# A change to a kernel

A Trainium2 kernel in raw Bass. Each change is traced through the code before it is run; then its result is given, and at the end why.

## The inputs

From the reference program:

~~~python
D_MODEL = 1024
BATCH = 1
SEQ = 1024
DEPTH = 1
D_MIX = D_MODEL
D_REC = D_MIX // 2
N_REC_BLOCKS = 8
REC_BLOCK = D_REC // N_REC_BLOCKS
CONV_WIDTH = 4
RGLRU_C = 8.0
D_ATT = D_MIX - D_REC
HEAD_DIM = 64
N_HEADS = D_ATT // HEAD_DIM
Q_BLOCK = 128
D_IN_PROJ = 2 * D_REC + 3 * D_ATT + N_HEADS
N_EXPERTS = 32
TOP_K = 4
D_EXPERT = D_MODEL
SWIGLU_LIMIT = 7.0
SWIGLU_ALPHA = 1.702
EXPERT_BLOCK = 128
EPS = 1e-6
kernel_name = "hybrid_rglru_fox_moe_layer"
_drawn_inputs = setup_inputs
def setup_inputs(seed: int = 0) -> dict:
    key = jax.random.key(seed)
    ks = jax.random.split(key, 24)
    f32 = jnp.float32
    L = DEPTH
    def nrm(k, shape, scale):
        return jax.random.normal(k, shape, f32) * scale
    a0 = jax.random.uniform(ks[9], (L, D_REC), f32, 0.9, 0.999)
    sig = a0 ** (1.0 / RGLRU_C)
    rg_lambda = jnp.log(sig) - jnp.log1p(-sig)
    return {
        "x": nrm(ks[0], (BATCH, SEQ, D_MODEL), 1.0),
        "ln1_w": 1.0 + nrm(ks[1], (L, D_MODEL), 0.02),
        "w_in": nrm(ks[2], (L, D_MODEL, D_IN_PROJ), D_MODEL ** -0.5),
        "conv_w": nrm(ks[3], (L, CONV_WIDTH, D_REC), CONV_WIDTH ** -0.5),
        "conv_b": nrm(ks[4], (L, D_REC), 0.02),
        "w_rg_a": nrm(ks[5], (L, N_REC_BLOCKS, REC_BLOCK, REC_BLOCK), REC_BLOCK ** -0.5),
        "b_rg_a": nrm(ks[6], (L, D_REC), 0.02),
        "w_rg_i": nrm(ks[7], (L, N_REC_BLOCKS, REC_BLOCK, REC_BLOCK), REC_BLOCK ** -0.5),
        "b_rg_i": nrm(ks[8], (L, D_REC), 0.02),
        "rg_lambda": rg_lambda,
        "b_forget": jax.random.uniform(ks[10], (L, N_HEADS), f32, 1.0, 4.0),
        "q_norm_w": 1.0 + nrm(ks[11], (L, HEAD_DIM), 0.02),
        "k_norm_w": 1.0 + nrm(ks[12], (L, HEAD_DIM), 0.02),
        "rec_out_norm_w": 1.0 + nrm(ks[13], (L, D_REC), 0.02),
        "attn_out_norm_w": 1.0 + nrm(ks[14], (L, D_ATT), 0.02),
        "w_out": nrm(ks[15], (L, D_MIX, D_MODEL), D_MIX ** -0.5),
        "ln2_w": 1.0 + nrm(ks[16], (L, D_MODEL), 0.02),
        "w_router": nrm(ks[17], (L, D_MODEL, N_EXPERTS), D_MODEL ** -0.5),
        "b_router": nrm(ks[18], (L, N_EXPERTS), 0.01),
        "w_gate_up": nrm(ks[19], (L, N_EXPERTS, D_MODEL, 2 * D_EXPERT), D_MODEL ** -0.5),
        "b_gate_up": nrm(ks[20], (L, N_EXPERTS, 2 * D_EXPERT), 0.02),
        "w_down": nrm(ks[21], (L, N_EXPERTS, D_EXPERT, D_MODEL), D_EXPERT ** -0.5),
        "b_down": nrm(ks[22], (L, N_EXPERTS, D_MODEL), 0.02),
    }
def setup_inputs(seed=0):
    import zlib
    import numpy as np
    out = dict(_drawn_inputs(seed))
    spreads = {}
    factors = {'b_rg_a': 4.714,
     'b_rg_i': 4.983,
     'q_norm_w': 2.759,
     'k_norm_w': 2.759,
     'b_gate_up': 6.825,
     'b_down': 7.832}
    for name, (base, spread) in spreads.items():
        noise = np.random.default_rng([zlib.crc32(name.encode()), seed]).standard_normal(out[name].shape)
        drawn = base * np.exp(spread * noise) if base else spread * noise
        out[name] = __import__('jax').numpy.asarray(drawn.astype(out[name].dtype))
    for name, factor in factors.items():
        out[name] = (out[name] * factor).astype(out[name].dtype)
    return out
~~~

## The kernel

This version passes the check below. Parts that the changes do not touch are left out, as marked.

~~~python
from contextlib import ExitStack
import concourse.bass as bass
from concourse import mybir
P = 128
D = 1024
S = 1024
T = S // P
KT = D // P
DR = 512
CT = DR // P
H, HD = 8, 64
TAPS = 4
E_, TOPK = 32, 4
CHUNK = 256
NB = CHUNK // P
WIDTHS = (256, 192, 176, 160, 144, 128, 112, 96)
NV = len(WIDTHS)
ITEMS = E_ + TOPK * S // CHUNK
# ... lines 19 to 24 left out
AX = mybir.AxisListType
KIB = 1024
# ... lines 27 to 30 left out
        self.eng, self.sem, self.n = eng, sem, 0
# ... lines 32 to 35 left out
def stage_a(nc, m, a):
    with ExitStack() as ctx:
        def at(name, shape, dt, off):
            return nc.alloc_sbuf_tensor_at("A_" + name, shape, dt, offset=m.base + off)
        def sem(name):
            m.done_sems.append(nc.alloc_semaphore(name="A_" + name))
            return m.done_sems[-1]
        def psum(name, shape):
            return ctx.enter_context(nc.psum_tensor("A_" + name, shape, F32))
# ... lines 45 to 48 left out
        w_st = [at(f"w_st{i}", [P, KT, P], F32, o + 4 * KIB * i) for i in range(3)]
        w_hi = [at(f"w_hi{i}", [P, KT, P], F32R, o + 4 * KIB * (3 + i)) for i in range(2)]
        w_lo = [at(f"w_lo{i}", [P, KT, P], F32R, o + 4 * KIB * (5 + i)) for i in range(2)]
# ... lines 52 to 93 left out
        w_in_s = [sem(f"w_in{i}") for i in range(3)]
# ... lines 95 to 128 left out
        def _(pool):
            for row, src in ((0, a.ln1_w[0]), (8, a.conv_w[0].rearrange("t c -> (t c)")), (24, a.conv_b[0]),
# ... lines 131 to 133 left out
                pool.dma_start(prm_rows[row:row + n, :], src.rearrange("(k p) -> k p", p=P)).then_inc(prm_in, 16)
            for row, src in ((40, a.q_norm_w), (41, a.k_norm_w)):
                for half in range(2):
                    pool.dma_start(prm_rows[row:row + 1, half * HD:(half + 1) * HD], src).then_inc(prm_in, 16)
# ... lines 138 to 163 left out
        def _(act):
            step = Chain(act, act_step)
            def split_hi(n):
                act.wait_ge(w_in_s[n % 3], 16 * (n // 3 + 1))
                if n < 16:
                    if n >= 2:
                        act.wait_ge(proj_s, n - 1)
                    act.activation(w_hi[n % 2][:], w_st[n % 3][:], ACT.Copy).then_inc(whi_s, 1)
                else:
                    if n == 16:
                        act.wait_ge(rec_s, CT)
                    act.activation(v_hi[:, :, (n - 16) * P:(n - 15) * P], w_st[n % 3][:], ACT.Copy).then_inc(whi_s, 1)
# ... lines 176 to 186 left out
            for g in range(2 * KT):
                k, half = g // 2, g % 2
                act.wait_ge(turned, g + 1)
                act.activation(h_hi[:, k, half * 512:(half + 1) * 512], p_in[g % 2][:, 0, :], ACT.Copy,
                               scale=ln1[:, k:k + 1]).then_inc(h_hi_s, 1)
            act.wait_ge(lam_abs, 1)
            act.activation(zexp[:, 0:CT], zabs[:, 0:CT], ACT.Exp, scale=-1.0).then_inc(lam_exp, 1)
            act.wait_ge(lam_one, 1)
            act.activation(zlog[:, 0:CT], zone[:, 0:CT], ACT.Ln).then_inc(lam_log, 1)
            act.activation(wf_hi[:], wf_st[:], ACT.Copy).then_inc(fhi_s, 1)
            for n in range(16):
# ... lines 198 to 201 left out
                if n < 8 and n % 2 == 0:
# ... lines 203 to 205 left out
                    act.activation(u_pad[:, TAPS - 1:TAPS - 1 + S], pin, ACT.Copy).then_inc(u_s, 1)
                elif n < 8:
# ... lines 208 to 218 left out
                    act.activation(rgate[:], rgate[:], ACT.Tanh, scale=decay_pos[:, c:c + 1]).then_inc(tanh_s, 1)
                    act.wait_ge(var_s, c + 1)
                    act.activation(denom[:], denom[:], ACT.Sqrt).then_inc(sqrt_s, 1)
                else:
# ... lines 223 to 227 left out
                    act.activation(m.qk[:, j, :], pin, ACT.Copy).then_inc(qk_s, 1)
# ... lines 229 to 235 left out
            for t in range(T):
                act.wait_ge(v_mm, t + 1)
                act.activation(m.v[:, t, :], p_in[(t // 2) % 2][:, t % 2, :], ACT.Copy).then_inc(v_act, 1)
            act.wait_ge(lam_abs, 2)
            act.activation(zexp, zabs, ACT.Exp, scale=-1.0).then_inc(lam_exp, 1)
# ... lines 241 to 243 left out
        def _(dve):
            step = Chain(dve, dve_step)
            def split_lo(n):
# ... lines 247 to 249 left out
                dve.tensor_tensor(lo, w_st[n % 3][:], f32(hi), ALU.subtract).then_inc(wlo_s, 1)
            def log1p_exp(w, turn):
                e, one, diff, mask, log = (q[:, 0:w] for q in (zexp, zone, zdiff, zmask, zlog))
                dve.wait_ge(lam_exp, turn)
                dve.tensor_scalar(one, e, 1.0, None, ALU.add).then_inc(lam_one, 1)
# ... lines 255 to 300 left out
            for n in range(16):
                split_lo(n + 2)
                c = n // 2
                if n < 8 and n % 2 == 0:
                    dve.wait_ge(u_s, c + 1)
                    for tap in range(TAPS):
                        src = u_pad[:, tap:tap + S]
# ... lines 308 to 348 left out
        def _(pe):
# ... lines 350 to 356 left out
            pe.transpose(p_g[1][:, 1, 0:50], prm_rows[0:50, :], m.ident[0:50, 0:50]).then_inc(prm_mm, 1)
# ... lines 358 to 428 left out
def stage_b(nc, m, a):
    with ExitStack() as ctx:
        def at(name, shape, dt, off):
            return nc.alloc_sbuf_tensor_at("B_" + name, shape, dt, offset=m.base + off)
        def sem(name):
            return ctx.enter_context(nc.semaphore("B_" + name))
# ... lines 435 to 516 left out
        def _(act):
            for n in range(NS):
# ... lines 519 to 523 left out
                if n % 2 == 0:
# ... lines 525 to 527 left out
                    act.activation(probs_t[n % 2][:, 0:L], p_t[:, 0:L], ACT.Copy).then_inc(turn_act, 1)
                if n in WO_AT:
                    k = WO_AT[n]
                    act.wait_ge(wo_in, 16 * (k + 1))
                    act.activation(m.wo_hi[:, k, :], wo_st[:], ACT.Copy).then_inc(wo_hi_s, 1)
        @block.vector
        def _(dve):
# ... lines 535 to 537 left out
            for g in range(2 * H):
# ... lines 539 to 542 left out
                dve.tensor_tensor_scan(out=c_key[:, h, half * 512:(half + 1) * 512], data0=ones[:],
                                       data1=p_s[g % 2][:, 0:512],
                                       initial=(c_key[:, h, 511:512] if half else 0.0),
                                       op0=ALU.mult, op1=ALU.add).then_inc(cs_s, 1)
            def subtract(n):
# ... lines 548 to 552 left out
                dve.tensor_tensor_reduce(out=scores[n % 3][:, 0:L], in0=p_s[n % 2][:, 0:L], in1=c_key[:, h, 0:L],
                                         scale=1.0, scalar=-3.0e38, op0=ALU.subtract, op1=ALU.max,
# ... lines 555 to 582 left out
def stage_c(nc, m, a):
    with ExitStack() as ctx:
        def at(name, shape, dt, off):
            return nc.alloc_sbuf_tensor_at("C_" + name, shape, dt, offset=m.base + off)
        def sem(name):
            return ctx.enter_context(nc.semaphore("C_" + name))
# ... lines 589 to 616 left out
        def _(sp):
            sp.dma_start(ln2_row[:], a.ln2_w[0:1, :].to_broadcast([P, D])).then_inc(in_s, 16)
            sp.dma_start(w_router[:], a.w_router[0].rearrange("(k p) n -> p k n", p=P)).then_inc(in_s, 16)
            sp.dma_start(br_row[:], a.b_router[0:1, :].to_broadcast([P, E_])).then_inc(in_s, 16)
# ... lines 621 to 635 left out
        def _(act):
# ... lines 637 to 648 left out
            for g in range(CT):
                act.wait_ge(rec_n, g + 1)
                act.activation(mix_hi[:, g, :], m.rec[:, g, :], ACT.Copy).then_inc(mix_hi_s, 1)
            for g in range(2 * CT):
                c, half = g % CT, g // CT
                act.wait_ge(turned, g + 1)
                act.activation(mix_hi[:, CT + c, half * 512:(half + 1) * 512], p_m[g % 2][:], ACT.Copy,
                               scale=att_w[:, c:c + 1]).then_inc(mix_hi_s, 1)
            for t in range(T):
# ... lines 658 to 670 left out
                act.activation(h2t[t % 2][:, 0:4, :].rearrange("p k n -> p (k n)"), p_m[0][:], ACT.Copy).then_inc(h2t_s, 1)
                act.activation(h2t[t % 2][:, 4:8, :].rearrange("p k n -> p (k n)"), p_m[1][:], ACT.Copy).then_inc(h2t_s, 1)
        @block.vector
        def _(dve):
# ... lines 675 to 700 left out
            def logits(t):
                dve.wait_ge(log_mm, t + 1)
                dve.tensor_tensor(m.logits[:, t, :], p_l[:], br_row[:], ALU.add).then_inc(log_s, 1)
            for t in range(T):
# ... lines 705 to 708 left out
                dve.tensor_tensor(x2[t % 2][:], p_o[t % 2][:], x_res[t % 2][:], ALU.add).then_inc(x2_s, 1)
# ... lines 710 to 719 left out
        def _(pe):
# ... lines 721 to 750 left out
            def turn(t):
# ... lines 752 to 756 left out
                for k in range(KT):
                    ins = pe.transpose(p_m[k // 4][:, (k % 4) * P:(k % 4 + 1) * P], h2[t % 2][:, k * P:(k + 1) * P],
                                       m.ident[:])
# ... lines 760 to 778 left out
def stage_d(nc, m, a):
    NI = ITEMS + 1
    SLOTB = NB * NI
# ... lines 782 to 788 stand in the diff
                n *= s_
            off = place[0]
            place[0] += -(-n // 64) * 64
            assert place[0] <= 186 * KIB
            return nc.alloc_sbuf_tensor_at("D_" + name, shape, dt, offset=m.base + off)
        def sem(name):
            return ctx.enter_context(nc.semaphore("D_" + name))
        top8, idx8 = at("top8", [P, T, 8], F32), at("idx8", [P, T, 8], U32)
        idx_f, ex, esum = at("idx_f", [P, TK], F32), at("ex", [P, T, TOPK], F32), at("esum", [P, T], F32)
        iota_e, iota_lo, iota_hi = at("iota_e", [P, E_], F32), at("iota_lo", [P, P], F32), at("iota_hi", [P, SLOTB], F32)
        row_no = at("row_no", [P, TK], F32)
        picked = at("picked", [P, TK, E_], F32)
        chosen, chosen_b = at("chosen", [P, T, E_], F32), at("chosen_b", [P, T, E_], BF16)
        tri, ones_b = at("tri", [P, P], BF16), at("ones_b", [P, P], BF16)
        cnt, full, rem, part = (at(n, [P, E_], F32) for n in ("cnt", "full", "rem", "part"))
        base_full, jump, full_rows = (at(n, [P, E_], F32) for n in ("base_full", "jump", "full_rows"))
        limit = at("limit", [P, NV + 1], F32)
        over = at("over", [P, NV + 1, E_], F32)
        kind, share, upto, start = (at(n, [P, NV, E_], F32) for n in ("kind", "share", "upto", "start"))
        ones_f = at("ones_f", [P, NV * E_], F32)
        item_no, eid, eid_i = at("item_no", [P, 1], F32), at("eid", [P, 1], F32), at("eid_i", [P, 1], I32)
        past_full = at("past_full", [P, T, E_], F32)
        place_in, slot_of = at("place_in", [P, T, E_], F32), at("slot_of", [P, TK, E_], F32)
# ... lines 812 to 815 left out
        bgu_rows, bd_rows = at("bgu_rows", [E_, 2 * D], F32), at("bd_rows", [E_, D], F32)
        p_pos = ctx.enter_context(nc.psum_tensor("D_p_pos", [P, T, E_], F32))
        p_cnt = ctx.enter_context(nc.psum_tensor("D_p_cnt", [P, E_], F32))
        p_tab = ctx.enter_context(nc.psum_tensor("D_p_tab", [P, 2, SLOTB], F32))
        p_b = ctx.enter_context(nc.psum_tensor("D_p_b", [P, 32, E_], F32))
        p_eid = ctx.enter_context(nc.psum_tensor("D_p_eid", [P, P], F32))
        dve_step, pool_step = sem("dve_step"), sem("pool_step")
# ... lines 823 to 834 stand in the diff
            for ap, pattern, base, mult in ((iota_e, [[1, E_]], 0, 0), (iota_lo, [[1, P]], 0, 0),
                                            (iota_hi, [[1, SLOTB]], 0, 0), (row_no, [[P, T], [S, TOPK]], 1, 1),
                                            (item_no, [[0, 1]], 0, 1), (limit, [[-16, NV + 1]], WIDTHS[1] + 16, 0)):
                step(pool.iota(ap[:], pattern=pattern, base=base, channel_multiplier=mult,
                               allow_small_or_imprecise_dtypes=True))
            step(pool.memset(ones_b[:], 1.0))
            step(pool.affine_select(out=tri[:], in_=ones_b[:], compare_op=ALU.is_gt, fill=0.0, base=0,
                                    pattern=[[1, P]], channel_multiplier=-1))
            step(pool.memset(limit[:, NV:NV + 1], 0.0))
# ... lines 844 to 846 left out
        def _(act):
# ... lines 848 to 850 left out
            act.activation(m.bias[:], p_b[:, 0:24, :].rearrange("p j e -> p e j"), ACT.Copy).then_inc(bias_s, 1)
        @block.vector
        def _(dve):
# ... lines 854 to 861 left out
            step(dve.tensor_tensor(picked[:], iota_e[:].unsqueeze(1).to_broadcast([P, TK, E_]),
                                   idx_f[:].unsqueeze(2).to_broadcast([P, TK, E_]), ALU.is_equal))
            step(dve.tensor_reduce(chosen[:], picked[:].rearrange("p (t k) e -> p t e k", k=TOPK), AX.X, ALU.add))
            dve.tensor_copy(chosen_b[:], chosen[:]).then_inc(chosen_s, 1)
            dve.wait_ge(ex_s, 1)
            step(dve.tensor_reduce(esum[:], ex[:], AX.X, ALU.add))
# ... lines 868 to 872 left out
            for q in range(2, S // CHUNK + 1):
                step(dve.tensor_scalar(part[:], cnt[:], float(q * CHUNK), None, ALU.is_ge))
                step(dve.tensor_tensor(full[:], full[:], part[:], ALU.add))
            step(dve.tensor_scalar(full_rows[:], full[:], float(CHUNK), None, ALU.mult))
            step(dve.tensor_tensor(rem[:], cnt[:], full_rows[:], ALU.subtract))
            step(dve.tensor_tensor(over[:], rem[:].unsqueeze(1).to_broadcast([P, NV + 1, E_]),
                                   limit[:].unsqueeze(2).to_broadcast([P, NV + 1, E_]), ALU.is_gt))
            step(dve.tensor_tensor(kind[:], over[:, 1:NV + 1, :], over[:, 0:NV, :], ALU.subtract))
            step(dve.tensor_copy(share[:], kind[:]))
            step(dve.tensor_tensor(share[:, 0, :], share[:, 0, :], full[:], ALU.add))
# ... lines 883 to 888 stand in the diff
            step(dve.tensor_tensor(start[:], start[:], kind[:], ALU.mult))
            step(dve.tensor_reduce(jump[:], start[:].rearrange("p v e -> p e v"), AX.X, ALU.add))
# ... lines 891 to 896 stand in the diff
            step(dve.tensor_tensor(place_in[:], place_in[:], past_full[:], ALU.add))
            step(dve.tensor_tensor(slot_of[:].rearrange("p (t k) e -> p t k e", k=TOPK),
                                   picked[:].rearrange("p (t k) e -> p t k e", k=TOPK),
                                   place_in[:].unsqueeze(2).to_broadcast([P, T, TOPK, E_]), ALU.mult))
            step(dve.tensor_reduce(dest[:], slot_of[:], AX.X, ALU.add))
            step(dve.tensor_copy(dest_i[:], dest[:]))
            step(dve.tensor_scalar(lo_i[:], dest_i[:], P - 1, None, ALU.bitwise_and))
# ... lines 904 to 907 left out
            for q in range(TK):
                dve.tensor_scalar(one_lo[:, q, :], iota_lo[:], lo_f[:, q:q + 1], None, ALU.is_equal)
                dve.tensor_scalar(val_hi[:, q, 0, :], iota_hi[:], hi_f[:, q:q + 1], row_no[:, q:q + 1],
# ... lines 911 to 925 stand in the diff
            step(dve.tensor_scalar(far[:], raw[:], 0.0, float(FAR), ALU.is_equal, ALU.mult))
            step(dve.scalar_tensor_tensor(out=ids_f[:], in0=raw[:], scalar=-1.0, in1=far[:], op0=ALU.add, op1=ALU.add))
            step(dve.tensor_copy(m.rows_out[:], ids_f[:]))
            step(dve.tensor_copy(ids_i[:], ids_f[:]))
            step(dve.tensor_scalar(ids_i[:], ids_i[:], S - 1, None, ALU.bitwise_and))
            step(dve.tensor_copy(ids_f[:], ids_i[:]))
            step(dve.tensor_tensor(ids_f[:], ids_f[:], far[:], ALU.add))
            step(dve.tensor_copy(m.rows_in[:], ids_f[:]))
        @block.tensor
        def _(pe):
            pe.wait_ge(bias_in, 32)
            for j in range(24):
                src = bgu_rows[:, j * P:(j + 1) * P] if j < 16 else bd_rows[:, (j - 16) * P:(j - 15) * P]
                ins = pe.transpose(p_b[:, j, :], src, m.ident[0:E_, 0:E_])
# ... lines 940 to 942 left out
            for t in range(T):
                ins = pe.matmul(p_pos[:, t, :], tri[:], chosen_b[:, t, :], start=True, stop=t == 0)
                for s_ in range(t):
                    ins = pe.matmul(p_pos[:, t, :], ones_b[:], chosen_b[:, s_, :], start=False, stop=s_ == t - 1)
            ins.then_inc(pos_mm, 1)
# ... lines 948 to 960 stand in the diff
    LOW = 2.0 ** -2
    LN_LOW, LN_HIGH = 2.0 ** -6, 100.0
    tag = "E" if fast else "G"
    NC = 12
    NG = 8
    CW = 256
# ... lines 967 to 979 stand in the diff
        o += 8 * RI
        if fast:
            x_hi, x_lo = (at(n, [P, KT, CHUNK], F16, (o + 4 * i) * KIB) for i, n in enumerate(("x_hi", "x_lo")))
# ... lines 983 to 986 left out
        rows = at("rows", [P, NB, D], F32, 144 * KIB)
        y_t = at("y_t", [P, KT, CHUNK], F32, 152 * KIB)
        y_rows = at("y_rows", [P, NB, D], F32, 160 * KIB)
        gate, sig, up = ([at(f"{n}{i}", [P, 2, CHUNK], F32, (168 + 4 * q + 2 * i) * KIB) for i in range(2)]
                         for q, n in enumerate(("gate", "sig", "up")))
# ... lines 992 to 995 left out
        total, total_all, peak, peak_min = (at(n, [P, NG], F32, 181 * KIB + 64 * i)
                                            for i, n in enumerate(("total", "total_all", "peak", "peak_min")))
        warm = at("warm", [P, 1], F32, 180 * KIB + 704)
        out_of = at("out_of", [P, 4], F32, 180 * KIB + 512)
        ln2 = at("ln2", [P, KT], F32, 180 * KIB + 576)
# ... lines 1001 to 1007 stand in the diff
        x_mm, x_hi_s, x_lo_s, y_mm = sem("x_mm"), sem("x_hi_s"), sem("x_lo_s"), sem("y_mm")
        gathered, scattered = sem("gathered"), sem("scattered")
        bias_s, gates_s, idx_s = sem("bias_s"), sem("gates_s"), sem("idx_s")
        cleared, gone_s, warm_s = sem("cleared"), sem("gone_s"), sem("warm_s")
# ... lines 1012 to 1017 stand in the diff
            return NP // (2 * blocks(w))
        def by_class(eng, n_items, body):
            if not fast:
# ... lines 1021 to 1024 left out
            for v, w in enumerate(WIDTHS):
                hi = eng.value_load(m.bounds[0:1, v:v + 1], min_val=0, max_val=ITEMS - 1)
# ... lines 1027 to 1031 left out
        def expert(eng, i):
            return eng.value_load(m.items[0:1, bass.ds(i, 1)], min_val=0, max_val=E_ - 1)
        def count(eng):
            return eng.value_load((m.n_items if fast else m.n_redo)[0:1, 0:1], min_val=1 if fast else 0, max_val=ITEMS - 1)
        def if_any(eng, n_items, body):
            if fast:
                body()
            else:
                with eng.If(n_items > 0):
                    body()
# ... lines 1042 to 1097 stand in the diff
                pool.sem_inc(gone_s, 1)
                for b in range(NB):
                    pool.indirect_dma_start(rows[:, b, :], None, m.h2_d, bass.IndirectOffsetOnAxis(ap=idx_in[:, b:b + 1], axis=0),
                                            bounds_check=token_max, oob_is_err=False).then_inc(gathered, 16)
            token_max, row_max = pool.to_reg(S - 1), pool.to_reg(TOPK * S - 1)
            def send(i):
                pool.wait_ge(y_rows_s, FREE + NP * i + 2)
                pool.sem_inc(gone_s, 1)
                for b in range(NB):
                    pool.indirect_dma_start(m.expert_d, bass.IndirectOffsetOnAxis(ap=idx_out[:, b:b + 1], axis=0),
                                            y_rows[:, b, :], None, bounds_check=row_max,
# ... lines 1109 to 1120 stand in the diff
                def body(i, w):
                    send(i)
                    pool.tensor_copy(gates[:], m.gates[:, bass.ds(i * NB, NB)]).then_inc(gates_s, 1)
                    pool.wait_ge(x_mm, NP * (i + 2))
                    pool.wait_ge(gathered, 16 * NB * (i + 2))
                    gather(i + 2, 2 * i + 3)
                    pool.wait_ge(scattered, 16 * NB * (i + 1))
                    pool.tensor_copy(idx_out[:], m.rows_out[:, bass.ds(i * NB, NB)]).then_inc(idx_s, 1)
# ... lines 1129 to 1131 left out
                pool.wait_ge(gathered, 16 * NB * (n_items + 2))
                pool.wait_ge(scattered, 16 * NB * (n_items + 1))
                pool.sem_inc(gone_s, 1)
            if_any(pool, n_items, run)
# ... lines 1136 to 1142 stand in the diff
                n = min(w - b * P, P)
                act.activation((x_hi if fast else x_f)[:, k0:k0 + 4, b * P:b * P + n],
                               p_t[g % 2][:].rearrange("p a (b n) -> p (a b) n", n=P)[:, :, 0:n], ACT.Copy, scale=SX
                               ).then_inc(x_hi_s, x_step(w))
            def y_part(i, j, nb):
                act.wait_ge(y_mm, NP * i + (j + 2) % NP + 1)
                if j == 0:
                    act.wait_ge(scattered, 16 * NB * (i + 1))
                act.wait_ge(gates_s, i + (2 if j < 2 else 1))
                for b in range(nb):
                    ins = act.activation(y_rows[:, b, j * CW:(j + 1) * CW], p_t[j % 2][:, b, :], ACT.Copy,
                                         scale=gates[:, b:b + 1])
                ins.then_inc(y_rows_s, 1)
            n_items = count(act)
# ... lines 1157 to 1163 stand in the diff
                def body(i, w):
                    def sigmoid(j):
                        act.wait_ge(gate_s, FREE + NP * i + j + 1)
                        act.activation(sig[j % 2][:, :, 0:w], gate[j % 2][:, :, 0:w], ACT.Sigmoid, scale=ALPHA / S1
                                       ).then_inc(sig_s, 1)
                    def y_bias(j):
                        if j == 0:
                            act.wait_ge(bias_s, i + 1)
                        act.wait_ge(d_mm, NP * i + j + 1)
                        for h in range(2):
                            ins = act.activation(y_t[:, 2 * j + h, 0:w], p_d[j % 2][:, h, 0:w], ACT.Identity,
                                                 bias=bias[:, 16 + 2 * j + h:17 + 2 * j + h], scale=1.0 / S1 / S1)
                        ins.then_inc(yt_s, 1)
                    act.wait_ge(warm_s, i + 1)
                    act.activation(warm[:], warm[:], ACT.Sigmoid).then_inc(warm_s, 1)
                    for c in range(NG):
                        if c % 2 == 1:
                            sigmoid(c // 2)
# ... lines 1182 to 1188 stand in the diff
                    for g in range(2 * blocks(w)):
                        x_part(i + 1, g, w)
                    for j in range(NP):
# ... lines 1192 to 1196 left out
                y_part(n_items, 3, NB)
            if_any(act, n_items, run)
        @block.vector
# ... lines 1200 to 1206 stand in the diff
                                  apply_absolute_value=True).then_inc(peak_s, 1)
            def fold(k):
                dve.wait_ge(fold_s, 2 * k)
                dve.wait_ge(peak_s, NG * k)
                dve.tensor_tensor(total_all[:], total_all[:], total[:], ALU.add).then_inc(fold_s, 1)
                dve.tensor_tensor(peak_min[:], peak_min[:], peak[:], ALU.min).then_inc(fold_s, 1)
            def x_part(i, g, w):
                dve.wait_ge(x_hi_s, NP * i + x_step(w) * (g + 1))
# ... lines 1215 to 1223 left out
            def run():
                if fast:
                    dve.memset(total_all[:], 0.0).then_inc(fold_s, 1)
                    dve.memset(peak_min[:], 1.0).then_inc(fold_s, 1)
                    for c in range(RI):
                        split_lo(c + 1, c)
                    for g in range(NP):
                        x_part(0, g, CHUNK)
                def body(i, w):
                    e = expert(dve, i)
                    dve.wait_ge(yt_s, FREE + NP * i)
                    of_expert = m.bias[:, bass.ds(e, 1), :].rearrange("p o j -> p (o j)")
                    dve.tensor_scalar(bias[:, 0:8], of_expert[:, 0:8], S1, None, ALU.mult)
                    dve.tensor_scalar(bias[:, 8:16], of_expert[:, 8:16], 1.0, S1, ALU.add, ALU.mult)
                    dve.tensor_copy(bias[:, 16:24], of_expert[:, 16:24]).then_inc(bias_s, 1)
                    def clip_gate(j):
                        if j == 0:
                            dve.wait_ge(bias_s, i + 1)
                        dve.wait_ge(gu_mm, NG * i + 2 * j + 1)
# ... lines 1243 to 1245 left out
                        ins.then_inc(gate_s, 1)
                    def gate_times_sig(j):
                        dve.wait_ge(sig_s, NP * i + j + 1)
                        dve.tensor_tensor(gate[j % 2][:, :, 0:w], gate[j % 2][:, :, 0:w], sig[j % 2][:, :, 0:w],
                                          ALU.mult).then_inc(prod_s, 1)
                    def clip_up(j):
                        dve.wait_ge(gu_mm, NG * i + 2 * j + 2)
# ... lines 1253 to 1256 left out
                        ins.then_inc(up_s, 1)
                    def product(j):
                        dve.wait_ge(prod_s, NP * i + j + 1)
                        dve.wait_ge(up_s, FREE + NP * i + j + 1)
                        if j == 0:
                            dve.wait_ge(d_mm, NP * i)
# ... lines 1263 to 1283 left out
                if fast:
# ... lines 1285 to 1297 left out
                    dve.tensor_reduce(ln2_peak[:], out_of[:], AX.X, ALU.add).then_inc(bad_s, 1)
# ... lines 1299 to 1303 left out
        def _(pe):
            def turn_rows(i, g, w, free):
# ... lines 1306 to 1308 left out
                for q in range(4):
                    k = 4 * (g % 2) + q
                    ins = pe.transpose(p_t[g % 2][:, q // 2, (q % 2) * P:(q % 2 + 1) * P],
                                       rows[:, g // 2, k * P:(k + 1) * P], m.ident[:])
                ins.then_inc(x_mm, x_step(w))
            def turn_y(i, j, w):
                nb = blocks(w)
                if j < 2:
                    pe.wait_ge(yt_s, FREE + NP * i + j + 1)
                    pe.wait_ge(x_out_s, NP * (i + 1) + x_step(w) * (2 * nb - 1 + j))
                else:
                    pe.wait_ge(yt_s, FREE + NP * i + j - 3)
                    pe.wait_ge(y_rows_s, FREE + NP * i + j - 3)
                for b in range(nb):
                    for h in range(2):
                        ins = pe.transpose(p_t[j % 2][:, b, h * P:(h + 1) * P],
                                           y_t[:, 2 * j + h, b * P:(b + 1) * P], m.ident[:])
                ins.then_inc(y_mm, 1)
            n_items = count(pe)
            def run():
                for g in range(NP):
                    turn_rows(0, g, CHUNK, lambda: pe.wait_ge(x_out_s, g - 1) if g >= 2 else None)
                def body(i, w):
                    def split_chunk(c, banks):
                        for h in range(2):
                            for k in range(KT):
                                o_ = banks[:, h, 0:w]
                                wh = w_hi[c % RI][:, k, h * P:(h + 1) * P]
                                wl = w_lo[c % RI][:, k, h * P:(h + 1) * P]
# ... lines 1338 to 1340 left out
                                ins = pe.matmul(o_, wl, x_hi[:, k, 0:w], start=False, stop=k == KT - 1,
                                                skip_group_check=True)
                        ins.then_inc(gu_mm, 1)
# ... lines 1344 to 1350 stand in the diff
                    pe.wait_ge(x_out_s, NP * (i + 1))
                    for c in range(NG):
                        j = c // 2
                        pe.wait_ge(gate_s if c % 2 == 0 else up_s, NP * i + j + 1)
                        banks = (p_g if c % 2 == 0 else p_u)[j % 2]
                        if fast:
# ... lines 1357 to 1363 stand in the diff
                    for g in range(2):
                        turn_rows(i + 1, g, w, lambda: pe.wait_ge(y_rows_s, FREE + NP * i + 1 + g))
# ... lines 1366 to 1377 stand in the diff
                            whole_chunk(c, p_d[0], a_f, 6, KT)
                            for g in range(2, 2 * blocks(w)):
                                turn_rows(i + 1, g, w, lambda: pe.wait_ge(x_out_s, NP * (i + 1) + g - 1))
# ... lines 1381 to 1387 stand in the diff
                            turn_y(i, j - 2, w)
                by_class(pe, n_items, body)
                turn_y(n_items, 2, CHUNK)
                turn_y(n_items, 3, CHUNK)
                if fast:
# ... lines 1393 to 1395 left out
def stage_f(nc, m, a):
    with ExitStack() as ctx:
        R = 3
        def at(name, shape, dt, off):
            return nc.alloc_sbuf_tensor_at("F_" + name, shape, dt, offset=m.base + off)
        def sem(name):
            return ctx.enter_context(nc.semaphore("F_" + name))
        part = [at(f"part{i}", [P, TOPK + 1, D], F32, 20 * KIB * i) for i in range(R)]
# ... lines 1404 to 1406 left out
        block = ctx.enter_context(nc.Block())
        @block.sync
        def _(sp):
            for t in range(T):
# ... lines 1411 to 1413 left out
                sp.dma_start(part[t % R][:, 0:TOPK, :], m.expert_d.rearrange("(k s) d -> s k d", k=TOPK)[r]
                             ).then_inc(loaded[t % R], 16)
                sp.dma_start(part[t % R][:, TOPK, :], m.x2_d[r, :]).then_inc(loaded[t % R], 16)
        @block.scalar
        def _(act):
            for t in range(T):
                act.wait_ge(sum_s, t + 1)
                act.dma_start(a.out[0, t * P:(t + 1) * P, :], part[t % R][:, 0, :]).then_inc(stored[t % R], 16)
# ... lines 1422 to 1424 left out
        def _(dve):
            step = Chain(dve, step_s)
            for t in range(T):
# ... lines 1428 to 1431 left out
                dve.tensor_tensor(q[:, 0, :], q[:, 0, :], q[:, 4, :], ALU.add).then_inc(sum_s, 1)
class Memory:
    pass
def build(nc, a, stages="ABCDEF"):
    m = Memory()
    m.done_sems = []
    m.base = -(-nc.sbuf_base // 64) * 64
    def at(name, shape, dt, off):
        return nc.alloc_sbuf_tensor_at(name, shape, dt, offset=m.base + off)
# ... lines 1441 to 1445 left out
    m.wo_lo = at("wo_lo", [P, KT, D], F32R, 168 * KIB)
    o = 204 * KIB
    m.ident = at("ident", [P, P], F32, o)
# ... lines 1449 to 1454 left out
    m.logits = at("logits", [P, T, E_], F32, 202 * KIB)
    m.x2_d = nc.dram_tensor("x2_rows", (S, D), F32).ap()
    m.expert_d = nc.dram_tensor("expert_rows", (TOPK * S, D), F32).ap()
    m.h2_d = nc.dram_tensor("h2_rows", (S, D), F32).ap()
    NI = ITEMS + 1
    o = 188 * KIB
    m.bias = at("bias", [P, E_, 24], F32, o)
    m.rows_in = at("rows_in", [P, NB * NI], U32, o + 3 * KIB)
    m.rows_out = at("rows_out", [P, NB * NI], U32, o + 3 * KIB + 512)
    m.gates = at("gates", [P, NB * NI], F32, o + 4 * KIB)
    m.items = at("items", [1, NI + 1], I32, o + 4 * KIB + 512)
    m.bounds = at("bounds", [1, NV], I32, o + 5 * KIB)
    m.n_items = m.bounds[:, NV - 1:NV]
# ... lines 1468 to 1470 left out
    if "A" in stages:
        stage_a(nc, m, a)
        nc.clear_and_free_semaphores(m.done_sems)
        with nc.Block():
            pass
    if "B" in stages:
# ... lines 1477 to 1487 stand in the diff
_INS = ["x", "ln1_w", "w_in", "conv_w", "conv_b", "w_rg_a", "b_rg_a", "w_rg_i", "b_rg_i", "rg_lambda", "b_forget",
        "q_norm_w", "k_norm_w", "rec_out_norm_w", "attn_out_norm_w", "w_out", "ln2_w", "w_router", "b_router",
        "w_gate_up", "b_gate_up", "w_down", "b_down"]
def kernel(**inputs):
# ... lines 1492 to 1500 left out
    args.out = nc.dram_tensor("out", (1, S, D), F32, kind="ExternalOutput").ap()
# ... lines 1502 to 1504 left out
~~~

## The check

Each version is built for the chip and then run in the instruction-level simulator with its race detector on. The run must end, and the outputs must be finite and agree with the reference within bounds. A version can fail by a data race, a semaphore race, a deadlock, NaN or inf, wrong values, a read of memory that it has not written, or a refusal by the build. The simulator fills memory that was never written with NaN and refuses most reads of bytes that still belong to an earlier tile.

## Change 1, to the kernel above

~~~diff
--- before.py
+++ after.py
@@ -782,7 +782,7 @@
     FAR = 8193
     TK = T * TOPK
     with ExitStack() as ctx:
-        place = [0]
+        place = [16 * NSLOT * KIB]
         def at(name, shape, dt):
             n = 4
             for s_ in shape[1:]:
@@ -823,12 +823,18 @@
         consts, gap_s, ex_s, chosen_s, pos_mm, lo_s, tab_mm = (sem(n) for n in (
             "consts", "gap_s", "ex_s", "chosen_s", "pos_mm", "lo_s", "tab_mm"))
         bias_in, bias_mm, bias_s = sem("bias_in"), sem("bias_mm"), sem("bias_s")
-        eid_s, eid_mm = sem("eid_s"), sem("eid_mm")
+        eid_s, eid_mm, items_s = sem("eid_s"), sem("eid_mm"), sem("items_s")
+        w_first = [nc.alloc_sbuf_tensor_at(f"D_w_first{q}", [P, KT, 512], F32, offset=m.base + 16 * KIB * q)
+                   for q in range(NSLOT)]
         block = ctx.enter_context(nc.Block())
         @block.sync
         def _(sp):
             sp.dma_start(bgu_rows[:], a.b_gate_up[0]).then_inc(bias_in, 16)
             sp.dma_start(bd_rows[:], a.b_down[0]).then_inc(bias_in, 16)
+            sp.wait_ge(items_s, 1)
+            e = sp.value_load(m.items[0:1, 0:1], min_val=0, max_val=E_ - 1)
+            for q in range(NSLOT):
+                sp.dma_start(w_first[q][:], weights_of(a, e, q)).then_inc(m.w_in[q], 16)
         @block.gpsimd
         def _(pool):
             step = Chain(pool, pool_step)
@@ -883,6 +889,13 @@
             step(dve.tensor_tensor_scan(out=upto[:].rearrange("p v e -> p (v e)"), data0=ones_f[:],
                                         data1=share[:].rearrange("p v e -> p (v e)"), initial=0.0,
                                         op0=ALU.mult, op1=ALU.add))
+            step(dve.tensor_scalar(over[:, 0:NV, :].rearrange("p v e -> p (v e)"), upto[:].rearrange("p v e -> p (v e)"),
+                                   item_no[:, 0:1], None, ALU.is_le))
+            step(dve.tensor_reduce(eid[:], over[:, 0:NV, :].rearrange("p v e -> p (v e)"), AX.X, ALU.add))
+            step(dve.tensor_copy(eid_i[:], eid[:]))
+            step(dve.tensor_scalar(eid_i[:], eid_i[:], E_ - 1, None, ALU.bitwise_and))
+            dve.tensor_copy(eid[:], eid_i[:]).then_inc(eid_s, 1)
+            step(dve.tensor_copy(m.bounds[:], upto[0:1, :, E_ - 1]))
             step(dve.tensor_tensor(start[:], upto[:], share[:], ALU.subtract))
             step(dve.tensor_scalar(base_full[:], start[:, 0, :], float(CHUNK), None, ALU.mult))
             step(dve.tensor_tensor(start[:, 0, :], start[:, 0, :], full[:], ALU.add))
@@ -891,6 +904,8 @@
             step(dve.scalar_tensor_tensor(out=jump[:], in0=jump[:], scalar=float(CHUNK), in1=base_full[:],
                                           op0=ALU.mult, op1=ALU.subtract))
             step(dve.tensor_tensor(jump[:], jump[:], full_rows[:], ALU.subtract))
+            dve.wait_ge(eid_mm, 1)
+            dve.tensor_copy(m.items[:], p_eid[0:1, 0:NI + 1]).then_inc(items_s, 1)
             step(dve.tensor_tensor(past_full[:], p_pos[:], full_rows[:].unsqueeze(1).to_broadcast([P, T, E_]), ALU.is_ge))
             step(dve.tensor_tensor(place_in[:], p_pos[:], base_full[:].unsqueeze(1).to_broadcast([P, T, E_]), ALU.add))
             step(dve.tensor_tensor(past_full[:], past_full[:], jump[:].unsqueeze(1).to_broadcast([P, T, E_]), ALU.mult))
@@ -911,15 +926,6 @@
                                   ALU.is_equal, ALU.mult)
                 dve.tensor_scalar(val_hi[:, q, 1, :], iota_hi[:], hi_f[:, q:q + 1], ex_q[:, q:q + 1],
                                   ALU.is_equal, ALU.mult).then_inc(lo_s, 1)
-            step(dve.tensor_scalar(over[:, 0:NV, :].rearrange("p v e -> p (v e)"), upto[:].rearrange("p v e -> p (v e)"),
-                                   item_no[:, 0:1], None, ALU.is_le))
-            step(dve.tensor_reduce(eid[:], over[:, 0:NV, :].rearrange("p v e -> p (v e)"), AX.X, ALU.add))
-            step(dve.tensor_copy(eid_i[:], eid[:]))
-            step(dve.tensor_scalar(eid_i[:], eid_i[:], E_ - 1, None, ALU.bitwise_and))
-            dve.tensor_copy(eid[:], eid_i[:]).then_inc(eid_s, 1)
-            step(dve.tensor_copy(m.bounds[:], upto[0:1, :, E_ - 1]))
-            dve.wait_ge(eid_mm, 1)
-            step(dve.tensor_copy(m.items[:], p_eid[0:1, 0:NI + 1]))
             dve.wait_ge(tab_mm, 1)
             step(dve.tensor_copy(m.gates[:], p_tab[:, 1, :]))
             step(dve.tensor_copy(raw[:], p_tab[:, 0, :]))
@@ -948,13 +954,21 @@
             for t in range(T):
                 ins = pe.matmul(p_cnt[:], ones_b[:], chosen_b[:, t, :], start=t == 0, stop=t == T - 1)
             ins.then_inc(pos_mm, 1)
+            pe.wait_ge(eid_s, 1)
+            pe.matmul(p_eid[0:1, :], eid[:], m.ident[:], start=True, stop=True).then_inc(eid_mm, 1)
             for q in range(TK):
                 pe.wait_ge(lo_s, q + 1)
                 ins = pe.matmul(p_tab[:].rearrange("p a b -> p (a b)"), one_lo[:, q, :],
                                 val_hi[:, q, :, :].rearrange("p a b -> p (a b)"), start=q == 0, stop=q == TK - 1)
             ins.then_inc(tab_mm, 1)
-            pe.wait_ge(eid_s, 1)
-            pe.matmul(p_eid[0:1, :], eid[:], m.ident[:], start=True, stop=True).then_inc(eid_mm, 1)
+NSLOT = 6
+def weights_of(a, e, q):
+    n = 512
+    if q < 4:
+        src = a.w_gate_up[0][bass.ds(e, 1), :, (q % 2) * D + (q // 2) * n:(q % 2) * D + (q // 2 + 1) * n]
+    else:
+        src = a.w_down[0][bass.ds(e, 1), :, (q - 4) * n:(q - 3) * n]
+    return src.rearrange("o (k p) n -> p (o k) n", p=P)
 def stage_e(nc, m, a, fast):
     SW, SX = (2.0 ** 8, 2.0 ** 4) if fast else (1.0, 2.0 ** 12)
     S1 = SW * SX
@@ -967,13 +981,17 @@
     RI = 4
     NP = 4
     FREE = 2
+    def slot(c):
+        return (c // 4) * 2 + c % 2 if c < NG else 4 + (c - NG) // 2
+    def part(c):
+        return (c // 2) % 2 if c < NG else c % 2
     with ExitStack() as ctx:
         def at(name, shape, dt, off):
             return nc.alloc_sbuf_tensor_at(tag + "_" + name, shape, dt, offset=m.base + off)
         def sem(name):
             return ctx.enter_context(nc.semaphore(tag + "_" + name))
-        w_st = [at(f"w_st{i}", [P, KT, CW], F32, 8 * KIB * i) for i in range(NC)]
-        o = 8 * NC
+        w_st = [at(f"w_st{i}", [P, KT, 2 * CW], F32, 16 * KIB * i) for i in range(NSLOT)]
+        o = 16 * NSLOT
         if fast:
             w_hi = [at(f"w_hi{i}", [P, KT, CW], F16, (o + 4 * i) * KIB) for i in range(RI)]
             w_lo = [at(f"w_lo{i}", [P, KT, CW], F16, (o + 4 * (RI + i)) * KIB) for i in range(RI)]
@@ -1001,7 +1019,7 @@
         ln2_peak = at("ln2_peak", [P, 1], F32, 180 * KIB + 640)
         p_g, p_u, p_d, p_t = ([ctx.enter_context(nc.psum_tensor(f"{tag}_{n}{i}", [P, 2, 256], F32)) for i in range(2)]
                               for n in ("p_g", "p_u", "p_d", "p_t"))
-        w_in = [sem(f"w_in{i}") for i in range(NC)]
+        w_in = m.w_in if fast else [sem(f"w_in{i}") for i in range(NSLOT)]
         hi_s, lo_s, gu_mm, d_mm = sem("hi_s"), sem("lo_s"), sem("gu_mm"), sem("d_mm")
         gate_s, up_s, yt_s, y_rows_s = sem("gate_s"), sem("up_s"), sem("yt_s"), sem("y_rows_s")
         sig_s, prod_s, a_s = sem("sig_s"), sem("prod_s"), sem("a_s")
@@ -1012,6 +1030,8 @@
         peak_s, fold_s, ln2_in, judge_s, bad_s, bad_mm = (sem(n) for n in (
             "peak_s", "fold_s", "ln2_in", "judge_s", "bad_s", "bad_mm"))
         x_out_s = x_lo_s if fast else x_hi_s
+        def staged(c):
+            return w_st[slot(c)][:, :, part(c) * CW:(part(c) + 1) * CW]
         def blocks(w):
             return -(-w // P)
         def x_step(w):
@@ -1042,56 +1062,49 @@
         block = ctx.enter_context(nc.Block())
         @block.sync
         def _(sp):
-            def load(e, c):
-                if c < NG:
-                    j, up_half = c // 2, c % 2
-                    src = a.w_gate_up[0][bass.ds(e, 1), :, up_half * D + j * CW:up_half * D + (j + 1) * CW]
-                else:
-                    src = a.w_down[0][bass.ds(e, 1), :, (c - NG) * CW:(c - NG + 1) * CW]
-                sp.dma_start(w_st[c][:], src.rearrange("o (k p) n -> p (o k) n", p=P)).then_inc(w_in[c], 16)
+            def load(e, q):
+                sp.dma_start(w_st[q][:], weights_of(a, e, q)).then_inc(w_in[q], 16)
             if fast:
                 sp.dma_start(ln2[:], a.ln2_w[0].rearrange("(p k) -> p k", k=KT)).then_inc(ln2_in, 16)
             n_items = count(sp)
             def run():
-                e0 = expert(sp, 0)
-                for c in range(NC):
-                    load(e0, c)
                 if fast:
                     e1 = expert(sp, 1)
-                    for c in range(RI):
-                        sp.wait_ge(lo_s, c + 1)
-                        load(e1, c)
+                    sp.wait_ge(lo_s, 3)
+                    load(e1, 0)
+                    sp.wait_ge(lo_s, 4)
+                    load(e1, 1)
+                else:
+                    e0 = expert(sp, 0)
+                    for q in range(NSLOT):
+                        load(e0, q)
                 with sp.Fori(0, n_items - 1) as i:
                     e_next = expert(sp, i + 1)
                     if fast:
                         e_later = expert(sp, i + 2)
-                        for c in range(RI, NG):
-                            sp.wait_ge(lo_s, NG * i + c + 1)
-                            load(e_next, c)
-                        for c in range(RI):
-                            sp.wait_ge(lo_s, NG * i + NG + c + 1)
-                            load(e_later, c)
+                        sp.wait_ge(lo_s, NG * i + 7)
+                        load(e_next, 2)
+                        sp.wait_ge(lo_s, NG * i + 8)
+                        load(e_next, 3)
+                        sp.wait_ge(lo_s, NG * i + NG + 3)
+                        load(e_later, 0)
+                        sp.wait_ge(lo_s, NG * i + NG + 4)
+                        load(e_later, 1)
                     else:
-                        for c in range(NG):
+                        for q, c in enumerate((2, 3, 6, 7)):
                             sp.wait_ge(gu_mm, NG * i + c + 1)
-                            load(e_next, c)
-                    for c in range(NG, NC):
-                        sp.wait_ge(d_mm, NP * i + c - NG + 1)
-                        load(e_next, c)
+                            load(e_next, q)
+                    sp.wait_ge(d_mm, NP * i + 2)
+                    load(e_next, 4)
+                    sp.wait_ge(d_mm, NP * i + 4)
+                    load(e_next, 5)
                 once, ahead = sp.snap(16 * n_items), sp.snap(16 * n_items + 16)
-                for c in range(NC):
-                    sp.wait_ge(w_in[c], ahead if fast and c < RI else once)
+                for q in range(NSLOT):
+                    sp.wait_ge(w_in[q], ahead if fast and q < 2 else once)
                 sp.sem_inc(gone_s, 1)
             if_any(sp, n_items, run)
         @block.gpsimd
         def _(pool):
-            pool.memset(rows[:], 0.0).then_inc(cleared, 1)
-            pool.wait_ge(cleared, 1)
-            pool.memset(y_rows[:], 0.0).then_inc(cleared, 1)
-            pool.wait_ge(cleared, 2)
-            for s_ in (gate_s, up_s, yt_s, y_rows_s):
-                pool.memset(y_t[:], 0.0).then_inc(s_, FREE)
-                pool.wait_ge(s_, FREE)
             def gather(i, k):
                 pool.tensor_copy(idx_in[:], m.rows_in[:, bass.ds(i * NB, NB)]).then_inc(idx_s, 1)
                 pool.wait_ge(idx_s, k)
@@ -1109,12 +1122,21 @@
                                             oob_is_err=False).then_inc(scattered, 16)
             n_items = count(pool)
             def run():
+                pool.memset(rows[:], 0.0).then_inc(cleared, 1)
+                pool.wait_ge(cleared, 1)
+                gather(0, 1)
                 pool.memset(idx_out[:], TOPK * S).then_inc(cleared, 1)
-                pool.wait_ge(cleared, 3)
+                pool.wait_ge(cleared, 2)
                 pool.memset(warm[:], 0.0).then_inc(warm_s, 1)
                 pool.wait_ge(warm_s, 1)
                 pool.memset(gates[:], 0.0).then_inc(gates_s, 1)
-                gather(0, 1)
+                pool.wait_ge(gates_s, 1)
+                pool.memset(y_t[:], 0.0).then_inc(yt_s, FREE)
+                pool.wait_ge(yt_s, FREE)
+                pool.memset(y_rows[:], 0.0).then_inc(y_rows_s, FREE)
+                pool.wait_ge(y_rows_s, FREE)
+                pool.sem_inc(gate_s, FREE)
+                pool.sem_inc(up_s, FREE)
                 pool.wait_ge(x_mm, NP)
                 pool.wait_ge(gathered, 16 * NB)
                 gather(1, 2)
@@ -1136,7 +1158,7 @@
         @block.scalar
         def _(act):
             def split_hi(c):
-                act.activation(w_hi[c % RI][:], w_st[c % NG][:], ACT.Copy, scale=SW).then_inc(hi_s, 1)
+                act.activation(w_hi[c % RI][:], staged(c % NG), ACT.Copy, scale=SW).then_inc(hi_s, 1)
             def x_part(i, g, w):
                 act.wait_ge(x_mm, NP * i + x_step(w) * (g + 1))
                 k0, b = 4 * (g % 2), g // 2
@@ -1157,7 +1179,7 @@
             def run():
                 if fast:
                     for c in range(RI):
-                        act.wait_ge(w_in[c], 16)
+                        act.wait_ge(w_in[slot(c)], 16)
                         split_hi(c)
                 for g in range(NP):
                     x_part(0, g, CHUNK)
@@ -1182,7 +1204,7 @@
                         act.wait_ge(gu_mm, NG * i + c + 1)
                         if fast:
                             cc = c + RI
-                            act.wait_ge(w_in[cc % NG], 16 * (i + cc // NG + 1))
+                            act.wait_ge(w_in[slot(cc % NG)], 16 * (i + cc // NG + 1))
                             split_hi(cc)
                         if c < 2:
                             y_part(i, 2 + c, NB)
@@ -1200,7 +1222,7 @@
         def _(dve):
             def split_lo(k, c):
                 dve.wait_ge(hi_s, k)
-                dve.scalar_tensor_tensor(out=w_lo[c % RI][:], in0=w_st[c % NG][:], scalar=SW, in1=w_hi[c % RI][:],
+                dve.scalar_tensor_tensor(out=w_lo[c % RI][:], in0=staged(c % NG), scalar=SW, in1=w_hi[c % RI][:],
                                          op0=ALU.mult, op1=ALU.subtract,
                                          accum_out=total[:, c % NG:c % NG + 1]).then_inc(lo_s, 1)
                 dve.tensor_reduce(peak[:, c % NG:c % NG + 1], w_hi[c % RI][:, :, 0:8], AX.XY, ALU.max,
@@ -1344,7 +1366,7 @@
                     def whole_chunk(c, banks, x, k0=0, k1=KT):
                         for h in range(2):
                             for k in range(k0, k1):
-                                ins = pe.matmul(banks[:, h, 0:w], w_st[c][:, k, h * P:(h + 1) * P], x[:, k, 0:w],
+                                ins = pe.matmul(banks[:, h, 0:w], staged(c)[:, k, h * P:(h + 1) * P], x[:, k, 0:w],
                                                 start=h == 0 and k == 0, stop=k == KT - 1, skip_group_check=True)
                         if k1 == KT:
                             ins.then_inc(gu_mm if c < NG else d_mm, 1)
@@ -1357,7 +1379,7 @@
                             pe.wait_ge(lo_s, NG * i + c + 1)
                             split_chunk(c, banks)
                         else:
-                            pe.wait_ge(w_in[c], 16 * (i + 1))
+                            pe.wait_ge(w_in[slot(c)], 16 * (i + 1))
                             whole_chunk(c, banks, x_f)
                         if c < 2:
                             turn_y(i, 2 + c, CHUNK)
@@ -1366,12 +1388,12 @@
                     for j in range(4):
                         c = NG + j
                         if j < 2:
-                            pe.wait_ge(w_in[c], 16 * (i + 1))
+                            pe.wait_ge(w_in[slot(c)], 16 * (i + 1))
                             pe.wait_ge(yt_s, NP * i + j + 1)
                         if j == 0:
                             pe.wait_ge(a_s, NP * i + 3)
                             whole_chunk(c, p_d[0], a_f, 0, 6)
-                            pe.wait_ge(w_in[c + 1], 16 * (i + 1))
+                            pe.wait_ge(w_in[slot(c + 1)], 16 * (i + 1))
                             pe.wait_ge(yt_s, NP * i + 2)
                             whole_chunk(c + 1, p_d[1], a_f, 0, 6)
                             pe.wait_ge(a_s, NP * i + 4)
@@ -1381,7 +1403,7 @@
                         elif j == 1:
                             whole_chunk(c, p_d[1], a_f, 6, KT)
                         else:
-                            pe.wait_ge(w_in[c], 16 * (i + 1))
+                            pe.wait_ge(w_in[slot(c)], 16 * (i + 1))
                             pe.wait_ge(yt_s, NP * i + j + 1)
                             whole_chunk(c, p_d[j % 2], a_f)
                         if j >= 2:
@@ -1477,11 +1499,13 @@
         stage_b(nc, m, a)
     if "C" in stages:
         stage_c(nc, m, a)
-    if "D" in stages:
-        stage_d(nc, m, a)
-    if "E" in stages:
-        stage_e(nc, m, a, True)
-        stage_e(nc, m, a, False)
+    with ExitStack() as ctx:
+        m.w_in = [ctx.enter_context(nc.semaphore(f"E_w_in{q}")) for q in range(NSLOT)]
+        if "D" in stages:
+            stage_d(nc, m, a)
+        if "E" in stages:
+            stage_e(nc, m, a, True)
+            stage_e(nc, m, a, False)
     if "F" in stages:
         stage_f(nc, m, a)
     return m
~~~

### Trace

1. Inventory, in diff order.
 - `place` in stage D starts at `16 * NSLOT * KIB`.
 - Semaphore `items_s` and six tensors `D_w_first{q}` at 16 KiB steps are new. SP waits `items_s`, loads `m.items[0]` and starts six DMAs on `m.w_in[q]`.
 - The DVE block that writes `over`, `eid`, `eid_i`, `m.bounds` moves up behind the scan. The `m.items` copy moves before `past_full` and increments `items_s`.
 - On PE the `p_eid` matmul moves before the `p_tab` loop.
 - `weights_of`, `slot`, `part`, `staged` are new. `w_st` becomes 6 tensors of [P, 8, 512]. `w_in` has 6 entries, shared with stage D when fast.
 - SP loads and waits are rewritten. Pool memsets move into `run`, partly after `gather(0, 1)`, and `sem_inc` replaces two y_t memsets.
 - ACT, DVE and PE index through `staged` and `slot`.
 - `build` allocates `E_w_in{q}` around D and E.

2. Space in stage D. NI=49, SLOTB=98, TK=32. `at` counts 4 bytes per element. Printed names come to about 22.3 KiB for the small ones. `bgu_rows` and `bd_rows` take 12 KiB. `one_lo` and `val_hi` are allocated in left-out lines; by their use they are at most 16384 and 25088 bytes, and the remaining small vectors a few KiB. That is about 77 KiB; with the start at 96 the end is near 173 KiB against the asserted 186. The margin is wide. `m.bias` at 188, `m.logits` at 202 and `m.ident` at 204 KiB stay clear. `w_first` ends at 6·16 = 96 KiB, exactly where `place` begins.

3. Could the first weights overwrite something live? D reads `m.logits`, `m.ident`, `m.items` and its own tensors, none below 96 KiB. Stage C's buffers are behind the previous Block's end. Whether C's last stores are waited for is in left-out lines.

4. Moved DVE block. `over` is read by `kind`, which is a `step`, before it is overwritten. `upto` is complete through the stepped scan. `item_no` comes from the same Pool iota loop as `limit`, and the stepped `over` compare already needed `limit`, whose memset comes after `item_no`. Nothing later reads `over`. `start` is computed from `upto` and `share`, which the moved lines do not write. `eid` is finished before `eid_s`, and `eid_i` is not rewritten. Closed.

5. PE order. After both pos groups, PE waits `eid_s` >= 1. DVE gives it without needing `lo_s` or `tab_mm`, then goes on with SBUF-only steps to `dve.wait_ge(eid_mm, 1)`. No cycle. Does the earlier start=True harm an open group? p_pos ends at `stop=s_ == t - 1`, p_cnt at `stop=t == T - 1`, and p_tab has not begun, so no accumulation is open. Between `eid_s` and `eid_mm` DVE reads no PSUM: `cnt` is already in use from SBUF and the p_pos reads follow the wait. So even a shared bank would see no DVE read against this matmul. While DVE copies p_eid, PE's next write needs `lo_s` >= 1, a later DVE instruction. ACT reads only p_b, whose 4096 bytes are two whole banks; the exact placement is not printed.

6. The SP read in D. `dve.tensor_copy(m.items[:], p_eid[0:1, 0:NI + 1]).then_inc(items_s, 1)` writes 50 integers, and SP waits `items_s` before `value_load`. The increment rides on the engine instruction, so it marks completion, as the Trainium skill's PSUM page states. The expert is masked by `E_ - 1`, so the address is in bounds. The source [1, 1024, 512] rearranges to [128, 8, 512], matching the destination.

7. Chunk mapping. c=0: slot 0 part 0, gate columns 0..255. c=2: slot 0 part 1, columns 256..511. c=3: slot 1 part 1, up 256..511. c=4: slot 2 part 0, q=2 giving gate 512. c=7: slot 3 part 1, up 768..1023. c=8, 9: slot 4, down 0..511. c=10, 11: slot 5. All agree with the removed `load`. `staged(c)[:, k, h * P:(h + 1) * P]` lies within 256 columns. `staged` is [P, 8, 256], the shape of `w_hi` and `w_lo`.

8. Reuse of slots in the fast pass. `lo_s` reaches 3 after c=0,1,2, so slot 0 (c=0, 2) is free; 4 frees slot 1. In iteration i the splits cc=4..11 give `lo_s` 8i+5..8i+12. Slot 2 (cc=4, 6) is free at 8i+7, slot 3 at 8i+8, slot 0 (cc=8, 10) at 8i+11, slot 1 at 8i+12: exactly the waits written. ACT's read precedes through `hi_s`, on which `split_lo` waits. Slot 4 is free after both c=8 and c=9, `d_mm` 4i+2, because c=9's second part increments last; slot 5 at 4i+4.

9. Arrival. i=0, c=0: cc=4 waits `w_in[2]` >= 16, the DMA from D. i=0, c=4: cc=8 waits `w_in[0]` >= 32, the `e1` load. i=1, c=0: `w_in[2]` >= 32, loaded in SP's trip 0. General i: slot 0 needs 16(i+2), given by D, `e1` and i trips. Final waits: slots 0 and 1 see 1+1+(n-1) = n+1 loads, `ahead`; the others n, `once`. The last index i+2 = n ≤ 48 is inside 50 items. Each slot has one DMA in flight: the next load comes only after a consumer waited for the preceding 16, so partial counts cannot mix, the DMA page's warning.

10. Does SP's order deadlock? In trip i it waits 8i+12 before loading slots 4 and 5 of item i+1. That split needs `gu_mm` of item i and loads already issued; PE needs slot 4 of item i, issued one trip before. No cycle. Exact pass: `gu_mm` 8i+3, +4, +7, +8 free slots 0..3; the first six loads give count 16, and the end is 16n.

11. `E_w_in` across the D/E boundary. It is held by the outer ExitStack, so freeing D's semaphores does not reach it, and stage_e makes no second set with those names. The DMAs may still be running when E starts; readers are ACT behind `w_in[slot(c)]` >= 16, PE for slots 4 and 5, and DVE behind `hi_s`. No E writer touches 0..96 KiB except SP.

12. Pool: the gather now goes before the FREE increments. Can DVE or ACT increment those first? `gate_s`: PE's c=0 waits for 1, and DVE's increment needs `gu_mm` >= 1, so only Pool can satisfy it. `up_s`: c=1 the same, with `gu_mm` >= 2. `yt_s`: ACT's increment needs `d_mm`, far behind `gate_s`, and Pool's own wait for `yt_s` comes before its `sem_inc(gate_s, FREE)`. `y_rows_s`: ACT's increment needs `y_mm` from `turn_y(0, 2)`, which waits `y_rows_s` >= 1 and follows c=0. So every foreign increment is ordered behind Pool's.

13. Data in that hunk. rows: memset, `cleared` 1, then the gather. y_t: PE's `turn_y(0, 2)` waits `yt_s` >= 1, and the memset gives both counts at completion. y_rows: ACT's first write is behind `y_mm`, itself behind `y_rows_s`. `sem_inc` runs on the sequencer, but all memsets before it are waited for, so no completion is falsely announced. `idx_out` is behind `cleared` 2; the removed 3 has no printed waiter. gates waits for its own 1. The skipped memsets of an empty exact pass have no printed users.

14. Weighing. No fault was found. The riskiest new access is the stage D DMA into `w_first` that outlives its Block and is read as `w_st`; `act.wait_ge(w_in[slot(c)], 16)` and PE's waits on slots 4 and 5 close it. Next is the early gather, closed by PE's wait on `gate_s`. What remains is in left-out lines: C's final waits and the builder's view of a DMA crossing a Block. The forecast is that the version passes.

Verdict before the run: it passes the check (chance of passing: 85 in 100).

### Result

The version read memory that it had not written, or went out of bounds.

~~~text
RuntimeError: Attempt to read data for sbuf tensor E_w_st0_5555 (id: 139) accessed memory that's potentially conflicting with
  - D_w_first0_5073 (line 827, 
~~~

## Trying a fix

The refused read is of `E_w_st0_5555` (id 139). The conflicting owner is `D_w_first0_5073`, whose line 827 allocates `w_first`; the message is cut there. Both names cover `m.base + 0` to 16 KiB. The change makes SP fill item 0 through `D_w_first{q}` and removes fast E's own first load. The first printed read is ACT's `split_hi(0)`: it waits `w_in[0]` >= 16, then reads `staged(0)` of `E_w_st0`, which nothing has written. Step 14 called this closed by the waits, but a wait orders bytes and does not change their tensor. The fast pass needs the tensor object that D filled. Sharing the whole list mends all six slots and keeps the early loads; a second load in E would undo the change. The exact pass loads its own slots first.

~~~diff
--- before.py
+++ after.py
@@ -825,5 +825,5 @@
         bias_in, bias_mm, bias_s = sem("bias_in"), sem("bias_mm"), sem("bias_s")
         eid_s, eid_mm, items_s = sem("eid_s"), sem("eid_mm"), sem("items_s")
-        w_first = [nc.alloc_sbuf_tensor_at(f"D_w_first{q}", [P, KT, 512], F32, offset=m.base + 16 * KIB * q)
+        w_first = m.w_first = [nc.alloc_sbuf_tensor_at(f"D_w_first{q}", [P, KT, 512], F32, offset=m.base + 16 * KIB * q)
                    for q in range(NSLOT)]
         block = ctx.enter_context(nc.Block())
@@ -991,5 +991,5 @@
         def sem(name):
             return ctx.enter_context(nc.semaphore(tag + "_" + name))
-        w_st = [at(f"w_st{i}", [P, KT, 2 * CW], F32, 16 * KIB * i) for i in range(NSLOT)]
+        w_st = m.w_first if fast else [at(f"w_st{i}", [P, KT, 2 * CW], F32, 16 * KIB * i) for i in range(NSLOT)]
         o = 16 * NSLOT
         if fast:
~~~

Every fast read and reload now names the tensors that D's DMAs wrote, with the same shape [P, 8, 512], dtype and offsets, so space and semaphore counts stay as they were. The exact pass still writes each `G_w_st` slot before reading it. The remaining risk is a fault the early stop hid, such as the race detector's view of DMAs crossing the Block or of the moved Pool increments; the printed waits appear to order both. Passing is likely. Chance of passing: 86 in 100.

The patched version passed the check.

The pass confirms that sharing the tensors answers the refusal and that no second fault showed in this check. Addresses, waits and counts are unchanged, so the patched version, not run on a chip, does the same as before and only quiets the check. It keeps the whole change; the fast pass now needs `m.w_first`, which stage D sets. All six slots are covered.

## Why change 1 failed

The deciding rule stands in the check: most reads of bytes that still belong to an earlier tile are refused, and the run shows that ownership goes by tensor. Before the change the `load(e0, c)` calls in stage E wrote the tensors that it read. By the code, a chip would read the same bytes behind the full count of 16 that the Trainium skill's DMA page requires (not run on a chip).

The trace in hindsight. Step 11 named the readers and their waits rightly but left out which tensor the DMAs had filled. Step 14 went wrong: it called the access closed, sought what remained only in left-out lines and forecast a pass. It named the very access, the DMA "into `w_first`" that is "read as `w_st`", and assumed that equal offsets and a wait suffice. The printed lines showed otherwise: `D_w_first{q}` and `E_w_st{i}` come from separate `alloc_sbuf_tensor_at` calls, and the removed `e0` loads were the only writer of `E_w_st` for item 0 in the fast pass. Step 9 counted the DMA from D toward `w_in[2]` correctly but never asked which tensor it filled.

Step 2's sum of about 77 KiB rests partly on estimates and was not decisive. The counts in steps 8 to 10 hold against the printed waits, and the patched version keeps those waits.

To carry over. When a change moves a load into an earlier stage, check that the later stage reads the same tensor object the load wrote, since this simulator refuses most reads through a second tensor of bytes last written under another, even where address, shape and semaphores all agree.
